# A change to a kernel

A Trainium2 kernel in raw Bass. Each change is traced through the code before it is run; then its result is given, and at the end why.

## The inputs

From the reference program:

~~~python
D_MODEL = 1024
BATCH = 1
SEQ = 1024
DEPTH = 1
DEC_BATCH = 8
DEC_SEQ = 16
PAST_LEN = 128
CHUNK = 64
WINDOW = 128
W_CHUNKS = WINDOW // CHUNK
HEAD_DIM = 64
N_HEADS = D_MODEL // HEAD_DIM
N_KV_HEADS = 4
GROUP = N_HEADS // N_KV_HEADS
Q_DIM = N_HEADS * HEAD_DIM
KV_DIM = N_KV_HEADS * HEAD_DIM
D_CONV = D_MODEL
CONV_W = 3
D_FF = ((8 * D_MODEL // 3 + 255) // 256) * 256
EPS = 1e-6
NEG_INF = -1e30
SCALE = HEAD_DIM ** -0.5
SPLITS = list(np.cumsum([D_CONV, D_CONV, D_CONV, Q_DIM, KV_DIM, KV_DIM, D_MODEL]))
IN_COLS = 3 * D_CONV + Q_DIM + 2 * KV_DIM + 2 * D_MODEL
kernel_name = "hybrid_shortconv_swa_sink_stream_step"
_drawn_inputs = setup_inputs
def setup_inputs(seed: int = 0) -> dict:
    key = jax.random.key(seed)
    ks = jax.random.split(key, 18)
    f32 = jnp.float32
    cache_len = min(WINDOW, PAST_LEN)
    nrm = lambda k, shape, s: jax.random.normal(k, shape, f32) * s
    return {
        "x_prompt": nrm(ks[0], (BATCH, SEQ, D_MODEL), 1.0),
        "x_sample": nrm(ks[1], (DEC_BATCH, DEC_SEQ, D_MODEL), 1.0),
        "state_conv": nrm(ks[2], (DEPTH, DEC_BATCH, CONV_W - 1, D_CONV), 1.0),
        "cache_k": nrm(ks[3], (DEPTH, DEC_BATCH, cache_len, N_KV_HEADS, HEAD_DIM), 1.0),
        "cache_v": nrm(ks[4], (DEPTH, DEC_BATCH, cache_len, N_KV_HEADS, HEAD_DIM), 1.0),
        "norm_mix_w": 1.0 + nrm(ks[5], (DEPTH, D_MODEL), 0.02),
        "w_in": nrm(ks[6], (DEPTH, D_MODEL, IN_COLS), D_MODEL ** -0.5),
        "conv_w": nrm(ks[7], (DEPTH, CONV_W, D_CONV), CONV_W ** -0.5),
        "q_norm_w": 1.0 + nrm(ks[8], (DEPTH, HEAD_DIM), 0.02),
        "k_norm_w": 1.0 + nrm(ks[9], (DEPTH, HEAD_DIM), 0.02),
        "sinks": nrm(ks[10], (DEPTH, N_HEADS), 0.5),
        "w_out": nrm(ks[11], (DEPTH, D_MODEL, D_MODEL), D_MODEL ** -0.5),
        "norm_ffn_w": 1.0 + nrm(ks[12], (DEPTH, D_MODEL), 0.02),
        "w_gate": nrm(ks[13], (DEPTH, D_MODEL, D_FF), D_MODEL ** -0.5),
        "w_up": nrm(ks[14], (DEPTH, D_MODEL, D_FF), D_MODEL ** -0.5),
        "w_down": nrm(ks[15], (DEPTH, D_FF, D_MODEL), D_FF ** -0.5),
    }
def setup_inputs(seed=0):
    import zlib
    import numpy as np
    out = dict(_drawn_inputs(seed))
    spreads = {}
    factors = {'q_norm_w': 8.0, 'sinks': 64.0, 'norm_ffn_w': 4.287}
    for name, (base, spread) in spreads.items():
        noise = np.random.default_rng([zlib.crc32(name.encode()), seed]).standard_normal(out[name].shape)
        drawn = base * np.exp(spread * noise) if base else spread * noise
        out[name] = __import__('jax').numpy.asarray(drawn.astype(out[name].dtype))
    for name, factor in factors.items():
        out[name] = (out[name] * factor).astype(out[name].dtype)
    return out
~~~

## The kernel

This version passes the check below. Parts that the changes do not touch are left out, as marked.

~~~python
from contextlib import ExitStack
import numpy as np
import concourse.bass as bass
from concourse import mybir
F32, F32R, BF16 = mybir.dt.float32, mybir.dt.float32r, mybir.dt.bfloat16
ALU = mybir.AluOpType
ACT = mybir.ActivationFunctionType
AX_X = mybir.AxisListType.X
P = 128
D = 1024
SEQ = 1024
DEC_B, DEC_T = 8, 16
TOK = SEQ + DEC_B * DEC_T
NT = TOK // P
NG = 3
G = TOK // NG
KT = D // P
HD = 64
NH, NKV = D // HD, 4
NV = NKV * HD
D_FF = 2816
FC = 256
NCH = D_FF // FC
# ... lines 24 to 40 left out
STEPS = 8
SLOTS = 3 * STEPS
PASSES = ((0, 0), (0, 1), (1, 0))
DU = 5
PAIRS = 2 * NCH
RING = 8
RAW_PIECES = 4
PASS_TILES = ((0, 2, 1, 3), (4, 6, 5, 7, 8))
# ... lines 49 to 55 stand in the diff
BANK_OF_PROD = (0, 1, 2, 3, 1, 3, 2)
LAST_ROWS = [(0, 0), (0, 1), (0, 2), (0, 3), (1, 0), (1, 1), (1, 2), (1, 3), (0, 4), (1, 4), (0, 5), (1, 5), (0, 6), (1, 6),
             (0, 7), (1, 7), (0, 8), (1, 8)]
LAST_POS = {ht: n for n, ht in enumerate(LAST_ROWS)}
LAST_BASE = 6 * NT
LAST_END = LAST_BASE + 2 * NT
def pair_unit(p, c, m):
    return 33 * p + (m if c == 0 else 3 * c - 1 + m)
def down_unit(p, c):
    return 33 * p + (4 + 3 * c if c < NCH - 1 else 32)
def pair_no(p, c, m):
    return PAIRS * p + 2 * c + m
UNIT = {}
for _p in range(2):
    for _c in range(NCH):
        UNIT[pair_unit(_p, _c, 0)] = (_p, _c, 0)
        UNIT[pair_unit(_p, _c, 1)] = (_p, _c, 1)
        UNIT[down_unit(_p, _c)] = (_p, _c, 2)
UNITS = len(UNIT)
SLOT0, PROD0, ROW0 = [0], [0], [0]
for _r in range(UNITS):
    _p, _c, _m = UNIT[_r]
# ... lines 78 to 84 stand in the diff
    def __init__(self, first, per=0, i=0):
        self.n = first + per * i
        self.slot = first % 2
        self.turn = first // 2 + (per // 2) * i
def build(nc, io):
    ctx = ExitStack()
    with ctx:
        def sb(name, shape, dt=F32):
            return ctx.enter_context(nc.sbuf_tensor(name, shape, dt))
        def sem(name):
            return ctx.enter_context(nc.semaphore(name))
# ... lines 96 to 102 left out
        (xs, xc, [_, xc_f]) = overlay(
            "xs_space", 2 * KT * TOK * 4,
            [("x_hi", [P, KT, TOK], F32R), ("x_lo", [P, KT, TOK], F32R)],
            [("xc_hi", [P, 7, 4, 320], F32R), ("xc_lo", [P, 7, 4, 320], F32R)],
            [("xc_pad", [P, 7, 4, 320], F32), ("xc_full", [P, 7, 4, 320], F32)])
# ... lines 108 to 150 left out
        ident = sb("ident", [P, P])
# ... lines 152 to 164 left out
        rms = sb("rms", [P, NT])
# ... lines 166 to 172 left out
        banks = ctx.enter_context(nc.psum_tensor("banks", [P, 8, 512], F32))
# ... lines 174 to 178 left out
        wbc_in = sem("wbc_in")
        consts_made = sem("consts_made")
        w_hi, w_lo = sem("w_hi_ready"), sem("w_lo_ready")
        sq_done, sd_done, rms_done, xn_ready = sem("sq_done"), sem("sd_done"), sem("rms_done"), sem("xn_ready")
        xw_ready = sem("xw_ready")
        nT_done, norm_hi, norm_lo = sem("nT_done"), sem("norm_hi"), sem("norm_lo")
        gemm_ready = sem("gemm_ready")
        bank_free = [sem(f"bank_free{g}") for g in range(NG)]
        smallT, small_done = sem("smallT"), sem("small_done")
        v_ready, v_half_used, v_done = sem("v_ready"), sem("v_half_used"), sem("v_done")
        k_ms, k_sd, k_rs = sem("k_ms"), sem("k_sd"), sem("k_rs")
        kt_ready, kout_done = sem("kt_ready"), sem("kout_done")
        pads_done, masks_done = sem("pads_done"), sem("masks_done")
        qs_staged, sq_staged, k_step = sem("qs_staged"), sem("sq_staged"), sem("k_step")
        qk_staged, v_staged = sem("qk_staged"), sem("v_staged")
        s0_done, s0_used, rs_ready = sem("s0_done"), sem("s0_used"), sem("rs_ready")
        s1_done, s2_done, s3_done = sem("scores_done"), sem("probsT_done"), sem("pv_done")
        soft_done, exp_done, p_ready = sem("soft_done"), sem("exp_done"), sem("p_ready")
        pt_ready, o_done = sem("pt_ready"), sem("o_done")
        conv_step, sg_used, merged = sem("conv_step"), sem("sg_used"), sem("merged")
# ... lines 199 to 205 stand in the diff
        c11_done, c12_done, c21_done, c22_done = sem("c11_done"), sem("c12_done"), sem("c21_done"), sem("c22_done")
        silu_done, h_mul, h_hi, h_lo = sem("silu_done"), sem("h_mul"), sem("h_hi"), sem("h_lo")
        y_ready, y_free = sem("y_ready"), sem("y_free")
        small_out, y_out = sem("small_out"), sem("y_out")
        kstore_out = sem("kstore_out")
# ... lines 211 to 231 left out
        def ring(n):
            n %= RING
            return ring_o[:, n] if n < 2 else ring_s[:, 0] if n == 2 else ring_w[:, 0] if n == 3 else ring_a[:, n - 4]
# ... lines 235 to 238 left out
        def slot_source(n):
# ... lines 240 to 244 left out
            q = pair_no(p, c, m)
            return {S2_PROD: w_sum(q, 1), A11_PROD: raw_block(r, 0, 0), S3_PROD: raw_block(r, 1, 0), S1_PROD: w_sum(q, 0),
                    A12_PROD: raw_block(r, 0, 1), S4_PROD: w_sum(q, 2), A22_PROD: raw_block(r, 1, 1)}[j]
        def slot_view(n, part):
# ... lines 249 to 264 stand in the diff
            def load(slab, halves_of):
                if not (isinstance(slab.n, int) and slab.n < 2):
                    sp.wait_ge(w_lo, slab.n - 1)
                for dst, src in halves_of:
# ... lines 269 to 272 left out
            def x_tile(t):
                sp.dma_start(X[:, t, :], xp[t] if t < NT - 1 else xsm).then_inc(x_in[t], 16)
# ... lines 275 to 303 left out
            def rows(slab, w, k0, hf):
# ... lines 305 to 354 left out
        def _(gp):
# ... lines 356 to 488 left out
            gp.dma_start(io["new_conv_sample"][0].rearrange("b r c -> (b r) c"), tout[2:2 + 2 * DEC_B, :])\
                .then_inc(small_out, 16)
            for n in range(OUT_SLAB + 1, FFN_SLAB):
                split_lo(Slab(n))
# ... lines 493 to 517 stand in the diff
            def split_hi(slab, *free):
                act.wait_ge(raw_in[slab.slot], 32 * (slab.turn + 1))
                if free:
                    slab_is_done(act, *free)
                act.activation(ws[slab.slot][0][:, :], raw[slab.slot][:, :], ACT.Copy).then_inc(w_hi, 1)
            def norm_squares(ph, t):
                if ph == 0:
# ... lines 525 to 535 stand in the diff
                norm_roots(ph, t, t + 1)
            def norm_hi_part(t):
                for h in range(2):
                    idx = 2 * t + h
                    act.wait_ge(nT_done, idx + 1)
                    src = banks[:, norm_bank(t, h), :].rearrange("p (k c) -> p k c", k=4)
                    act.activation(xs[0][:, 4 * h:4 * h + 4, t * P:(t + 1) * P], src, ACT.Copy).then_inc(norm_hi, 1)
            act.wait_ge(consts_made, 11)
            act.activation(sd[:, 0:1], eps[:, :], ACT.Sqrt).then_inc(sq_done, 1)
            norm_stats(0, 0)
            split_hi(Slab(0))
            norm_stats(0, 1)
            def v_rows(t):
                act.wait_ge(v_ready, t + 1)
                act.activation(V[:, 1 + t, :], banks[:, t % DU, 0:NV], ACT.Copy).then_inc(v_done, 1)
# ... lines 551 to 627 left out
            def unit(i, c, g):
                f = PAIR_FEAT + 10 * i + c
                bank = banks[:, g, 0:G]
# ... lines 631 to 681 left out
            def slot_hi(n):
                r, j = SLOT_OF[n]
                p, c, m = UNIT[r]
                if n >= RING:
                    old, k = SLOT_OF[n - RING]
                    if UNIT[old][2] == 2:
                        act.wait_ge(y_ready, ROW0[old] + len(PASS_TILES[UNIT[old][0]]) * (k // 2 + 1))
                    else:
                        act.wait_ge(f_used, PROD0[old] + k + 1)
                elif n >= 4:
                    act.wait_ge(d_ready, LAST_END)
                elif n == 3:
                    act.wait_ge(w_lo, FFN_SLAB - 1)
                act.wait_ge(f_raw[r % 2], 16 * RAW_PIECES * (r // 2 + 1))
                if m < 2:
                    sums = {S2_PROD: 2, S3_PROD: 3, S1_PROD: 1, S4_PROD: 4}.get(j)
                    if sums is not None:
# ... lines 699 to 712 stand in the diff
                slot_hi(n)
            for t in range(4):
                norm_stats(1, t)
            mix_hi(0)
            mix_hi(1)
            for n in range(4, RING - 1):
                slot_hi(n)
            def product_1(q, p, u):
                act.wait_ge(f_used, u + A11_PROD + 1)
                if q > 0:
                    act.wait_ge(c12_done, q)
                    if q % 2 == 0:
                        act.wait_ge(h_mul, 3 * (q // 2))
                    else:
                        act.wait_ge(u2_done, q)
                act.activation(p1_f[:, 0:HALF[p]], banks[:, 1, 0:HALF[p]], ACT.Copy).then_inc(p1_done, 1)
            def pair(p, c, m):
# ... lines 730 to 732 left out
                for j in range(7):
                    if m == 0 and j == 5:
                        act.wait_ge(f_used, u + A12_PROD + 1)
                        act.activation(g[:, 0, 0:nb], banks[:, 1, 0:nb], ACT.Silu).then_inc(c11_done, 1)
# ... lines 737 to 740 left out
                if m == 0:
                    act.wait_ge(c12_done, q + 1)
                    act.activation(g[:, 0, nb:2 * nb], g[:, 0, nb:2 * nb], ACT.Silu).then_inc(silu_done, 1)
                    act.wait_ge(c22_done, q + 1)
                    act.wait_ge(c21_done, q + 1)
                    act.activation(g[:, 1, 0:2 * nb], g[:, 1, 0:2 * nb], ACT.Silu).then_inc(silu_done, 1)
                else:
                    act.wait_ge(c11_done, q + 1)
                    act.wait_ge(h_mul, 3 * (ci + 1))
                    act.activation(h_act[ci % 2][:, 0, :, 0:2 * nb], g[:, :, 0:2 * nb], ACT.Copy).then_inc(h_hi, 1)
            def down(p, c):
                r = down_unit(p, c)
                n0 = SLOT0[r] + RING - 1
                for j in range(4):
# ... lines 755 to 770 stand in the diff
                down(p, NCH - 1)
        @block.vector
# ... lines 773 to 787 stand in the diff
                    idx = 2 * t + h
                    dve.wait_ge(norm_hi, idx + 1)
                    src = banks[:, norm_bank(t, h), :].rearrange("p (k c) -> p k c", k=4)
                    where = (slice(None), slice(4 * h, 4 * h + 4), slice(t * P, (t + 1) * P))
                    dve.tensor_tensor(xs[1][where], src, xs[0][where].bitcast(F32), ALU.subtract).then_inc(norm_lo, 1)
            dve.wait_ge(wbc_in, 16)
            norm_scale(0, 0)
            norm_scale(0, 1)
            for t in range(NT):
                norm_lo_part(t)
                if t + 2 < NT:
                    norm_scale(0, t + 2)
# ... lines 800 to 858 left out
            def conv(i, jj, g):
                lo, hi = u_parts(g)
                base = 18 * i + 3 * (3 * jj + g)
                dve.wait_ge(bank_free[g], PAIR_FEAT + 10 * i + 4 * jj + 2)
                for k in range(3):
# ... lines 864 to 866 left out
                    parts = [(A[:, jj, lo:hi], U[:, lo + k:hi + k])]
# ... lines 868 to 880 left out
            def unit(i, c, g):
                f = PAIR_FEAT + 10 * i + c
                bank = banks[:, g, 0:G]
# ... lines 884 to 950 left out
            def add_rows(s, hf, x_turn=None):
                for t in range(NT):
# ... lines 953 to 958 left out
                    dve.tensor_tensor(x, banks[:, 3 + t % DU, :], x, ALU.add).then_inc(d_free, 1)
# ... lines 960 to 966 left out
            def weight_sums(r):
# ... lines 968 to 970 left out
                if r >= 3:
                    dve.wait_ge(f_lo, SLOT0[pair_unit(*divmod(q - 2, PAIRS)[:1], (q - 2) % PAIRS // 2, q % 2) + 1])
                elif r == 0:
                    dve.wait_ge(d_ready, LAST_BASE)
                dve.tensor_tensor(w_sum(q, 0), raw_block(r, 1, 0), raw_block(r, 1, 1), ALU.add).then_inc(f_sum, 1)
                dve.wait_ge(f_sum, 4 * q + 1)
                dve.tensor_tensor(w_sum(q, 1), w_sum(q, 0), raw_block(r, 0, 0), ALU.subtract).then_inc(f_sum, 1)
                dve.tensor_tensor(raw_block(r, 1, 0), raw_block(r, 0, 0), raw_block(r, 1, 0), ALU.subtract).then_inc(f_sum, 1)
# ... lines 979 to 999 stand in the diff
                dve.wait_ge(d_ready, LAST_BASE + n + 1)
                dve.wait_ge(d_free, NT * (4 + hf) + t + 1)
                dve.tensor_tensor(x, banks[:, 4 + n % 4, :], x, ALU.add).then_inc(d_free, 1)
            dve.wait_ge(wbc_in, 32)
            weight_sums(0)
            for n in range(len(LAST_ROWS)):
# ... lines 1006 to 1018 stand in the diff
                u, nb = PROD0[r], HALF[p]
                g, u2, u3, tmp = Gt[ci % 2], u2_f[:, 0:nb], u3_f[:, 0:nb], p1_f[:, 0:nb]
                dve.wait_ge(p1_done, q + 1)
                dve.tensor_tensor(u2, banks[:, 0, 0:nb], tmp, ALU.add).then_inc(u2_done, 1)
                dve.wait_ge(f_used, u + S3_PROD + 1)
                dve.wait_ge(u2_done, q + 1)
                dve.tensor_tensor(u3, banks[:, 2, 0:nb], u2, ALU.add).then_inc(u3_done, 1)
                dve.wait_ge(f_used, u + S1_PROD + 1)
                dve.wait_ge(u3_done, q + 1)
                if m == 0:
                    for at, src, w in SECOND[p]:
                        ins = dve.tensor_tensor(g[:, 1, at:at + w], banks[:, 3, src:src + w], u3[:, src:src + w], ALU.add)
                    ins.then_inc(c22_done, 1)
                    dve.wait_ge(f_used, u + S4_PROD + 1)
                    for at, src, w in SECOND[p]:
                        ins = dve.tensor_tensor(g[:, 0, at:at + w], banks[:, 3, src:src + w], u2[:, src:src + w], ALU.add)
                    ins.then_inc(c12_done, 1)
                    dve.wait_ge(f_used, u + A22_PROD + 1)
                    dve.tensor_tensor(g[:, 1, 0:nb], banks[:, 2, 0:nb], u2, ALU.add).then_inc(c21_done, 1)
# ... lines 1038 to 1053 left out
                dve.wait_ge(f_used, u + A22_PROD + 1)
                dve.tensor_tensor(u2, banks[:, 2, 0:nb], u2, ALU.add).then_inc(c21_done, 1)
                dve.wait_ge(c21_done, q + 1)
                dve.tensor_tensor(g[:, 1, 0:nb], u2, g[:, 1, 0:nb], ALU.mult).then_inc(h_mul, 1)
            def h_lo_part(p, c):
# ... lines 1059 to 1061 left out
                dve.tensor_tensor(h[:, 1, :, 0:2 * nb], Gt[ci % 2][:, :, 0:2 * nb], h[:, 0, :, 0:2 * nb].bitcast(F32),
                                  ALU.subtract).then_inc(h_lo, 1)
            def add_row(p, c, hf, k):
                tiles = PASS_TILES[p]
                t = tiles[k]
                n = ROW0[down_unit(p, c)] + len(tiles) * hf + k
                x = X[:, t, hf * 512:(hf + 1) * 512]
                dve.wait_ge(y_ready, n + 1)
                if c == 0:
# ... lines 1071 to 1117 stand in the diff
            def feature_unit(slot, free, g, hooks={}, bank=None):
                bank = g if bank is None else bank
                if free is not None:
                    pe.wait_ge(bank_free[bank], free)
                for kt in range(KT):
                    if kt in hooks:
                        hooks[kt]()
                    for n, (w, x) in enumerate(PASSES):
                        mm = pe.matmul(banks[:, bank, 0:G], ws[slot][w][:, kt * P:(kt + 1) * P],
                                       xs[x][:, kt, g * G:(g + 1) * G],
                                       start=(kt == 0 and n == 0), stop=(kt == KT - 1 and n == 2))
                mm.then_inc(gemm_ready, 1)
            def norm_transpose(t):
                pe.wait_ge(xn_ready, t + 1)
                for h in range(2):
# ... lines 1133 to 1135 left out
                    for k in range(4):
                        kt = 4 * h + k
                        mm = pe.transpose(banks[:, norm_bank(t, h), k * P:(k + 1) * P],
# ... lines 1139 to 1141 left out
            def v_unit(t, half):
                for k in range(KT // 2):
                    for n, (w, x) in enumerate(PASSES):
                        mm = pe.matmul(banks[:, t % DU, 0:NV], xs[x][:, 4 * half + k, t * P:(t + 1) * P],
# ... lines 1146 to 1158 left out
            for t in range(NT):
# ... lines 1160 to 1164 left out
                mm = v_unit(t, 0)
# ... lines 1166 to 1191 left out
            for t in range(2):
                for a in range(2):
                    mm = pe.transpose(banks[:, 6, (2 * t + a) * P:(2 * t + a + 1) * P],
# ... lines 1195 to 1207 left out
            def s1(i, t, u):
# ... lines 1209 to 1211 left out
                if u < 2:
# ... lines 1213 to 1223 left out
                    for jj in range(2):
                        b = 2 * u + jj
                        for n, (q_part, k_part) in enumerate(((q_hi[:, par, b, :], k_hi[:, par, :]),
                                                              (q_hi[:, par, b, :], k_lo[:, :]),
                                                              (q_lo[:, b, :], k_hi[:, par, :]))):
                            for s in range(2):
                                half = slice(HD * s, HD * (s + 1))
                                mm = pe.matmul(scores[:, 2 * s + jj, :], q_part[half], k_part[half],
                                               start=False, stop=(jj == 1 and n == 2), skip_group_check=True)
                else:
                    pe.wait_ge(s0_used, STEPS * i + t + 1)
                    pe.wait_ge(v_staged, STEPS * i + t + 1)
                    off = P - DEC_T - DEC_T * t
                    pe.matmul(scores[:, 0, P:2 * P], halves[:, :], window[:, off:off + P], start=True, stop=False,
                              skip_group_check=True)
                    for k, keys in enumerate((ks[:, par, :], ksmp[:, :])):
                        mm = pe.matmul(scores[:, 0, k * P:(k + 1) * P],
# ... lines 1241 to 1243 left out
            def s2(i, t, u):
                z = SLOTS * i + 3 * t + u
                pe.wait_ge(p_ready, z + 1)
                for k in range(2):
                    for h in range(4 if u < 2 else 1):
                        mm = pe.transpose(banks[:, 5 + k, h * P:(h + 1) * P], Pb[:, (3 * t + u) % 2, h, k * P:(k + 1) * P],
                                          ident[:, :])
                mm.then_inc(s2_done, 1)
            def s3(i, t, u, s0_before=None):
# ... lines 1253 to 1259 left out
                if u < 2:
                    for s in range(2):
                        for k in range(2):
                            for e in range(2):
                                mm = pe.matmul(banks[HD * e:HD * (e + 1), 7, s * P:(s + 1) * P],
                                               vst[:, par, k, HD * s:HD * (s + 1)], PT[:, k, 2 * s + e, :],
                                               start=(k == 0), stop=(k == 1))
                else:
                    for s in range(2):
                        for k, v in enumerate((cv[:, par, s, :, :], vsmp[:, s, :, :])):
                            twice = v.rearrange("p a d -> p (a d)")
                            mm = pe.matmul(banks[:, 7, HD * s:HD * (s + 1)], twice, PT[:, k, 0, HD * s:HD * (s + 1)],
# ... lines 1272 to 1274 left out
            with pe.Fori(0, 2) as i:
# ... lines 1276 to 1292 left out
                for jj in range(2):
                    f = PAIR_FEAT + 10 * i + 8 + jj
                    pe.wait_ge(w_lo, FEAT + f + 1)
                    for g in range(NG):
                        last = {0: lambda: s2(i, STEPS - 1, 2), 4: lambda: s3(i, STEPS - 1, 2)}
# ... lines 1298 to 1305 left out
            for h in range(2):
                pe.wait_ge(bank_free[h], OUT_FEAT)
                for k in range(4):
                    mm = pe.transpose(banks[0:2 + 2 * DEC_B, h, k * P:(k + 1) * P], tails[:, 4 * h + k, :], ident[:, :])
                mm.then_inc(tailsT, 1)
            def row_unit(bank, slot, act_slot, t):
                for k in range(2):
                    for n, (w, x) in enumerate(PASSES):
                        mm = pe.matmul(banks[:, bank, :], acts[act_slot][:, k, x, t * P:(t + 1) * P],
                                       ws[slot][w][:, k * 512:(k + 1) * 512],
                                       start=(k == 0 and n == 0), stop=(k == 1 and n == 2))
                mm.then_inc(d_ready, 1)
            def row_units(slot, s, act_slot):
                for t in range(NT):
                    if t >= DU:
                        pe.wait_ge(d_free, NT * s + t - DU + 1)
                    elif not isinstance(s, int) or s > 0:
                        pe.wait_ge(d_free, NT * (s - 1) + t + (DU if t + DU < NT else 0) + 1)
                    row_unit(3 + t % DU, slot, act_slot, t)
            for c in range(3):
                pe.wait_ge(m_lo, c + 1)
                for hf in range(2):
# ... lines 1328 to 1358 stand in the diff
                nb, bank = HALF[p], BANK_OF_PROD[j]
                for k in range(4):
                    for z, (w, x) in enumerate(PASSES):
                        mm = pe.matmul(banks[:, bank, 0:nb], ring(n)[:, w, k * P:(k + 1) * P],
                                       xc[x][:, X_OF_PROD[j], k, 0:nb], start=(start and k == 0 and z == 0),
                                       stop=(k == 3 and z == 2), skip_group_check=True)
                mm.then_inc(f_used, 1)
# ... lines 1366 to 1405 stand in the diff
                        between[hf]()
# ... lines 1407 to 1418 stand in the diff
_OUTS = [("y_prompt", (1, SEQ, D)), ("y_sample", (DEC_B, DEC_T, D)), ("new_conv_prompt", (1, 1, 2, D)),
         ("new_k_prompt", (1, 1, P, NKV, HD)), ("new_v_prompt", (1, 1, P, NKV, HD)),
         ("new_conv_sample", (1, DEC_B, 2, D)), ("new_k_sample", (1, DEC_B, DEC_T, NKV, HD)),
         ("new_v_sample", (1, DEC_B, DEC_T, NKV, HD))]
# ... lines 1423 to 1436 left out
~~~

## The check

Each version is built for the chip and then run in the instruction-level simulator with its race detector on. The run must end, and the outputs must be finite and agree with the reference within bounds. A version can fail by a data race, a semaphore race, a deadlock, NaN or inf, wrong values, a read of memory that it has not written, or a refusal by the build. The simulator fills memory that was never written with NaN and refuses most reads of bytes that still belong to an earlier tile.

## Change 1, to the kernel above

~~~diff
--- before.py
+++ after.py
@@ -49,7 +49,9 @@
 HALF = (256, 320)
 TILE_COL = {0: 0, 2: P, 1: 2 * P, 3: 3 * P, 4: 0, 6: P, 8: 2 * P, 5: 3 * P, 7: 4 * P}
 SECOND = (((2 * P, 0, 2 * P),), ((3 * P, 0, 2 * P), (2 * P + HD, 2 * P, HD)))
-MIX = ((0, 1, 0, P), (2, 3, P, P), (4, 5, 0, P), (6, 7, P, P), (8, 8, 2 * P, HD))
+MIX = ((0, 1, 0, P, 0), (2, 3, P, P, 0), (8, 8, 2 * P, HD, 4), (4, 5, 0, P, 4), (6, 7, P, P, 4))
+NORM_POS = {t: n for n, t in enumerate((0, 1, 2, 3, 8, 4, 5, 6, 7))}
+TAIL_CHUNK = 3
 B11, B21, B22, T1, T2, T3, T4 = range(7)
 S2_PROD, A11_PROD, S3_PROD, S1_PROD, A12_PROD, S4_PROD, A22_PROD = range(7)
 X_OF_PROD = (T2, B11, T3, T1, B21, B22, T4)
@@ -78,7 +80,17 @@
     SLOT0.append(SLOT0[-1] + (7 if _m < 2 else 4))
     PROD0.append(PROD0[-1] + (7 if _m < 2 else 0))
     ROW0.append(ROW0[-1] + (0 if _m < 2 else 2 * len(PASS_TILES[_p])))
+BORDER = (ROW0[down_unit(0, NCH - 2)], ROW0[down_unit(0, NCH - 1) + 1])
 SLOT_OF = [(r, j) for r in range(UNITS) for j in range(SLOT0[r + 1] - SLOT0[r])]
+def row_bank(n):
+    return n % 4 + (0 if BORDER[0] <= n < BORDER[1] else 4)
+T_POS = {T1: 1, T2: 2, T4: 3, T3: 4}
+COPY_POS = {B11: 1, B22: 2, B21: 3}
+HI_ORDER = (T2, B11, T3, T1, B21, B22, T4)
+HI_POS = {x: n + 1 for n, x in enumerate(HI_ORDER)}
+LO_T_DONE = ({T2: 2, T3: 4, T1: 6, T4: 8}, {T2: 13, T3: 14, T1: 15, T4: 16})
+LO_B_DONE = ({B11: 4, B21: 5, B22: 6, T2: 0, T3: 0, T1: 0, T4: 0},
+             {B11: 17, B21: 18, B22: 19, T2: 10, T3: 11, T1: 12, T4: 13})
 def norm_bank(t, h):
     return 5 + (2 * t + h) % 3
 class Slab:
@@ -199,7 +211,8 @@
         tail_step, tailsT, tout_done = sem("tail_step"), sem("tailsT"), sem("tout_done")
         m_hi, m_lo = sem("m_hi"), sem("m_lo")
         d_ready, d_free = sem("d_ready"), sem("d_free")
-        tr_done, xc_copy, xc_T, xc_hi, xc_lo = sem("tr_done"), sem("xc_copy"), sem("xc_T"), sem("xc_hi_done"), sem("xc_lo_done")
+        tr_done, xc_copy, xc_T, xc_hi = sem("tr_done"), sem("xc_copy"), sem("xc_T"), sem("xc_hi_done")
+        xc_lo_dve, xc_lo_pool = sem("xc_lo_dve"), sem("xc_lo_pool")
         f_raw = [sem("f_raw0"), sem("f_raw1")]
         f_sum, f_hi, f_lo, f_used = sem("f_sum"), sem("f_hi"), sem("f_lo"), sem("f_used")
         p1_done, u2_done, u3_done = sem("p1_done"), sem("u2_done"), sem("u3_done")
@@ -249,16 +262,14 @@
             out = ring(n)[:, part, :]
             return out if UNIT[SLOT_OF[n][0]][2] == 2 else out.rearrange("p (k c) -> p k c", k=4)
         def mix_block(i, which):
-            t0, t1, _, w = MIX[i]
+            t0, t1, _, w, base = MIX[i]
             h = 1 if which in ("B21", "B22") else 0
             odd = which in ("B12", "B22")
             bank, col = (2 * odd + h, 0) if t0 != t1 else (h, HD * odd)
-            return banks[:, bank, :].rearrange("p (k c) -> p k c", k=4)[:, :, col:col + w]
-        def mix_cols(buf, i, first, count):
-            _, _, off, w = MIX[i]
-            if count == 1:
-                return buf[:, first, :, off:off + w]
-            return buf[:, first:first + count, :, off:off + w]
+            return banks[:, base + bank, :].rearrange("p (k c) -> p k c", k=4)[:, :, col:col + w]
+        def mix_cols(buf, i, x):
+            _, _, off, w, _ = MIX[i]
+            return buf[:, x, :, off:off + w]
         block = ctx.enter_context(nc.Block())
         @block.sync
         def _(sp):
@@ -493,25 +504,28 @@
             def slot_lo(n):
                 gp.wait_ge(f_hi, n + 1)
                 gp.tensor_tensor(slot_view(n, 1), slot_source(n), slot_view(n, 0).bitcast(F32), ALU.subtract).then_inc(f_lo, 1)
-            def mix_lo(i):
-                gp.wait_ge(xc_hi, 2 * i + 1)
-                gp.wait_ge(xc_T, 4 * i + 3)
-                gp.tensor_tensor(mix_cols(xc[1], i, 0, 3), mix_cols(xc_f, i, 0, 3), mix_cols(xc[0], i, 0, 3).bitcast(F32),
-                                 ALU.subtract).then_inc(xc_lo, 1)
+            def mix_lo(i, parts):
+                for x in parts:
+                    gp.wait_ge(xc_hi, 7 * i + HI_POS[x])
+                    gp.wait_ge(xc_T, 4 * i + {B11: 1, B21: 0, B22: 4}.get(x, 4))
+                    gp.tensor_tensor(mix_cols(xc[1], i, x), mix_cols(xc_f, i, x), mix_cols(xc[0], i, x).bitcast(F32),
+                                     ALU.subtract).then_inc(xc_lo_pool, 1)
             for n in range(4):
                 slot_lo(n)
-            mix_lo(0)
-            mix_lo(1)
+            mix_lo(0, (B11, B21, B22))
+            mix_lo(1, (B11, B21, B22))
             for n in range(4, RING - 1):
                 slot_lo(n)
             for r in range(UNITS):
                 p, c, m = UNIT[r]
-                for n in range(SLOT0[r] + RING - 1, min(SLOT0[r + 1] + RING - 1, SLOT0[UNITS])):
+                if (p, c, m) == (0, TAIL_CHUNK, 1):
+                    mix_lo(2, (B11, B21, B22))
+                for j, n in enumerate(range(SLOT0[r] + RING - 1, min(SLOT0[r + 1] + RING - 1, SLOT0[UNITS]))):
                     slot_lo(n)
-                    if p == 0 and m == 2 and c == NCH - 2 and n == SLOT0[r] + RING - 1:
-                        mix_lo(2)
-                        mix_lo(3)
-                        mix_lo(4)
+                    if (p, c, m) == (0, NCH - 2, 2) and j == 0:
+                        mix_lo(3, (T2, T3, T1, T4, B11, B21, B22))
+                    if (p, c, m) == (0, NCH - 2, 2) and j == 2:
+                        mix_lo(4, (B11, B21, B22))
             gp.wait_ge(small_out, 64)
         @block.scalar
         def _(act):
@@ -525,11 +539,11 @@
                     act.wait_ge(x_in[t], 16)
                 else:
                     act.wait_ge(d_free, LAST_BASE + LAST_POS[1, t] + 1)
-                act.wait_ge(sq_done, (NT + 6) * ph + t + 1)
-                scratch = scratch_p[:, :] if ph == 0 else junk[:, :] if t < 4 else xn_f[:, 0, :]
+                act.wait_ge(sq_done, (NT + 6) * ph + (NORM_POS[t] if ph else t) + 1)
+                scratch = scratch_p[:, :] if ph == 0 else junk[:, :] if t < 4 else xn_f[:, 1, :]
                 act.activation(scratch, X[:, t, :], ACT.Square, accum_out=ss[:, t:t + 1]).then_inc(sq_done, 1)
             def norm_roots(ph, t0, t1):
-                act.wait_ge(sq_done, (NT + 6) * ph + t1 + 1)
+                act.wait_ge(sq_done, (NT + 6) * ph + (NORM_POS[t1 - 1] + 1 if ph else t1) + 1)
                 act.activation(sd[:, t0:t1], ss[:, t0:t1], ACT.Sqrt, bias=eps[:, :], scale=1.0 / D).then_inc(sd_done, t1 - t0)
             def norm_stats(ph, t):
                 norm_squares(ph, t)
@@ -699,14 +713,23 @@
                         act.wait_ge(f_sum, 4 * pair_no(p, c, m) + sums)
                 act.activation(slot_view(n, 0), slot_source(n), ACT.Copy).then_inc(f_hi, 1)
             def mix_hi(i):
-                t0, t1, _, _ = MIX[i]
-                act.wait_ge(tr_done, 2 * (t1 + 1))
-                for x, name in ((B11, "B11"), (B21, "B21"), (B22, "B22")):
-                    act.activation(mix_cols(xc_f, i, x, 1), mix_block(i, name), ACT.Copy).then_inc(xc_copy, 1)
-                act.wait_ge(xc_copy, 3 * i + 3)
-                act.activation(mix_cols(xc[0], i, 0, 3), mix_cols(xc_f, i, 0, 3), ACT.Copy).then_inc(xc_hi, 1)
-                act.wait_ge(xc_T, 4 * i + 4)
-                act.activation(mix_cols(xc[0], i, 3, 4), mix_cols(xc_f, i, 3, 4), ACT.Copy).then_inc(xc_hi, 1)
+                def copy(x, name):
+                    act.activation(mix_cols(xc_f, i, x), mix_block(i, name), ACT.Copy).then_inc(xc_copy, 1)
+                act.wait_ge(tr_done, 2 * (NORM_POS[MIX[i][1]] + 1))
+                if i == 3:
+                    act.wait_ge(f_used, PROD0[pair_unit(0, NCH - 1, 1) + 1])
+                copy(B11, "B11")
+                copy(B22, "B22")
+                if i != 2:
+                    copy(B21, "B21")
+                for x in HI_ORDER:
+                    if x == T3 and i == 2:
+                        copy(B21, "B21")
+                    if x in T_POS:
+                        act.wait_ge(xc_T, 4 * i + T_POS[x])
+                    else:
+                        act.wait_ge(xc_copy, 3 * i + COPY_POS[x])
+                    act.activation(mix_cols(xc[0], i, x), mix_cols(xc_f, i, x), ACT.Copy).then_inc(xc_hi, 1)
             act.wait_ge(w_lo, FFN_SLAB)
             act.wait_ge(m_lo, 4)
             for n in range(4):
@@ -755,16 +778,20 @@
                     if n0 + j < SLOT0[UNITS]:
                         slot_hi(n0 + j)
                     if p == 0 and c == NCH - 2 and j == 0:
-                        mix_hi(2)
                         mix_hi(3)
+                    if p == 0 and c == NCH - 2 and j == 2:
                         mix_hi(4)
             for p in range(2):
                 for c in range(NCH):
                     pair(p, c, 0)
-                    if p == 0 and 2 <= c < 7:
-                        norm_squares(1, c + 2)
-                    if p == 0 and c == 7:
-                        norm_roots(1, 4, NT)
+                    if p == 0 and c == TAIL_CHUNK - 1:
+                        norm_stats(1, NT - 1)
+                    if p == 0 and c == TAIL_CHUNK:
+                        mix_hi(2)
+                    if p == 0 and TAIL_CHUNK < c <= TAIL_CHUNK + 4:
+                        norm_squares(1, c - TAIL_CHUNK + 3)
+                    if p == 0 and c == TAIL_CHUNK + 5:
+                        norm_roots(1, 4, NT - 1)
                     pair(p, c, 1)
                     if c >= 1:
                         down(p, c - 1)
@@ -773,15 +800,16 @@
         def _(dve):
             def norm_scale(ph, t):
                 xn, wbc = ((xn_p, wbc_p), (xn_f, wbc_f))[ph]
-                q = NT * ph + t
+                pos = NORM_POS[t] if ph else t
+                q = NT * ph + pos
                 dve.wait_ge(sd_done, q + 1)
                 dve.reciprocal(rms[:, t:t + 1], sd[:, t:t + 1]).then_inc(rms_done, 1)
                 if ph == 0 and t >= 2:
                     dve.wait_ge(nT_done, 2 * (t - 1))
-                if ph == 1 and t >= 2:
-                    dve.wait_ge(tr_done, 2 * (t - 1))
+                if ph == 1 and pos >= 2:
+                    dve.wait_ge(tr_done, 2 * (pos - 1))
                 dve.wait_ge(rms_done, q + 1)
-                dve.scalar_tensor_tensor(out=xn[:, t % 2, :], in0=X[:, t, :], scalar=rms[:, t:t + 1], in1=wbc[:, :],
+                dve.scalar_tensor_tensor(out=xn[:, pos % 2, :], in0=X[:, t, :], scalar=rms[:, t:t + 1], in1=wbc[:, :],
                                          op0=ALU.mult, op1=ALU.mult).then_inc(xn_ready, 1)
             def norm_lo_part(t):
                 for h in range(2):
@@ -979,21 +1007,22 @@
                 dve.wait_ge(f_sum, 4 * q + 2)
                 dve.tensor_tensor(w_sum(q, 2), raw_block(r, 0, 1), w_sum(q, 1), ALU.subtract).then_inc(f_sum, 1)
             def mix(i):
-                dve.wait_ge(xc_copy, 3 * i + 3)
-                dve.tensor_tensor(mix_cols(xc_f, i, T1, 1), mix_block(i, "B12"), mix_cols(xc_f, i, B11, 1), ALU.subtract)\
-                    .then_inc(xc_T, 1)
-                dve.tensor_tensor(mix_cols(xc_f, i, T3, 1), mix_cols(xc_f, i, B22, 1), mix_block(i, "B12"), ALU.subtract)\
-                    .then_inc(xc_T, 1)
-                dve.wait_ge(xc_T, 4 * i + 1)
-                dve.tensor_tensor(mix_cols(xc_f, i, T2, 1), mix_cols(xc_f, i, B22, 1), mix_cols(xc_f, i, T1, 1), ALU.subtract)\
-                    .then_inc(xc_T, 1)
-                dve.wait_ge(xc_T, 4 * i + 3)
-                dve.tensor_tensor(mix_cols(xc_f, i, T4, 1), mix_block(i, "B21"), mix_cols(xc_f, i, T2, 1), ALU.subtract)\
-                    .then_inc(xc_T, 1)
-            def mix_lo(i):
-                dve.wait_ge(xc_hi, 2 * i + 2)
-                dve.tensor_tensor(mix_cols(xc[1], i, 3, 4), mix_cols(xc_f, i, 3, 4), mix_cols(xc[0], i, 3, 4).bitcast(F32),
-                                  ALU.subtract).then_inc(xc_lo, 1)
+                def step(x, a, b):
+                    dve.tensor_tensor(mix_cols(xc_f, i, x), a, b, ALU.subtract).then_inc(xc_T, 1)
+                dve.wait_ge(xc_copy, 3 * i + COPY_POS[B11])
+                step(T1, mix_block(i, "B12"), mix_cols(xc_f, i, B11))
+                dve.wait_ge(xc_copy, 3 * i + COPY_POS[B22])
+                dve.wait_ge(xc_T, 4 * i + T_POS[T1])
+                step(T2, mix_block(i, "B22"), mix_cols(xc_f, i, T1))
+                dve.wait_ge(xc_copy, 3 * i + COPY_POS[B21])
+                dve.wait_ge(xc_T, 4 * i + T_POS[T2])
+                step(T4, mix_block(i, "B21"), mix_cols(xc_f, i, T2))
+                step(T3, mix_cols(xc_f, i, B22), mix_block(i, "B12"))
+            def mix_lo(i, x):
+                dve.wait_ge(xc_hi, 7 * i + HI_POS[x])
+                dve.wait_ge(xc_T, 4 * i + 4)
+                dve.tensor_tensor(mix_cols(xc[1], i, x), mix_cols(xc_f, i, x), mix_cols(xc[0], i, x).bitcast(F32),
+                                  ALU.subtract).then_inc(xc_lo_dve, 1)
             def last_add(n):
                 hf, t = LAST_ROWS[n]
                 x = X[:, t, hf * 512:(hf + 1) * 512]
@@ -1006,13 +1035,17 @@
                 last_add(n)
                 if 5 <= n < 9:
                     norm_scale(1, n - 5)
-                if n == 10:
+                if n == 8:
                     mix(0)
-                if n == 13:
-                    mix_lo(0)
+                if n == 9:
+                    mix_lo(0, T2)
+                if n == 11:
                     mix(1)
-                if n == 15:
-                    mix_lo(1)
+                if n == 12:
+                    mix_lo(1, T2)
+                if 13 <= n < 16:
+                    for i in range(2):
+                        mix_lo(i, (T3, T1, T4)[n - 13])
             weight_sums(1)
             def pair(p, c, m):
                 r, q, ci = pair_unit(p, c, m), pair_no(p, c, m), NCH * p + c
@@ -1071,47 +1104,50 @@
                     dve.wait_ge(d_free, LAST_BASE + LAST_POS[hf, t] + 1)
                 else:
                     dve.wait_ge(y_free, ROW0[down_unit(p, c - 1)] + len(tiles) * hf + k + 1)
-                dve.tensor_tensor(x, banks[:, 4 + n % 4, :], x, ALU.add).then_inc(y_free, 1)
+                dve.tensor_tensor(x, banks[:, row_bank(n), :], x, ALU.add).then_inc(y_free, 1)
             def sums_ahead(r):
                 if r + 2 < UNITS and UNIT[r + 2][2] < 2:
                     weight_sums(r + 2)
             for p in range(2):
                 last = NCH - 1
                 for c in range(NCH):
+                    border = p == 0 and c == last
+                    if p == 0 and c == TAIL_CHUNK:
+                        norm_scale(1, NT - 1)
+                    if border:
+                        norm_scale(1, 4)
+                        norm_scale(1, 5)
                     pair(p, c, 0)
                     sums_ahead(pair_unit(p, c, 0))
-                    if p == 0 and c == last:
-                        norm_scale(1, 4)
-                        norm_scale(1, 5)
+                    if p == 0 and c == TAIL_CHUNK:
+                        mix(2)
+                        for x in (T2, T3, T1, T4):
+                            mix_lo(2, x)
+                    if border:
+                        norm_scale(1, 6)
+                        norm_scale(1, 7)
                     if c == 1:
                         h_lo_part(p, 0)
                     pair(p, c, 1)
                     sums_ahead(pair_unit(p, c, 1))
                     if c == 0:
                         continue
-                    if p == 0 and c == last:
-                        mix(2)
+                    if border:
+                        mix(3)
                     for hf in range(2):
                         for k in range(len(PASS_TILES[p])):
                             add_row(p, c - 1, hf, k)
                             if hf == 0 and k == 1:
                                 h_lo_part(p, c)
-                            if p == 0 and c == last and hf == 0 and k >= 2:
-                                norm_scale(1, 4 + k)
-                            if p == 0 and c == last and hf == 1 and k == 0:
-                                mix_lo(2)
-                                mix(3)
-                            if p == 0 and c == last and hf == 1 and k == 1:
-                                norm_scale(1, 8)
-                            if p == 0 and c == last and hf == 1 and k == 3:
-                                mix_lo(3)
-                                mix(4)
+                        if border and hf == 0:
+                            mix(4)
+                            mix_lo(4, T2)
                     sums_ahead(down_unit(p, c - 1))
                 for hf in range(2):
                     for k in range(len(PASS_TILES[p])):
                         add_row(p, last, hf, k)
-                        if p == 0 and hf == 0 and k == 1:
-                            mix_lo(4)
+                        if p == 0 and hf == 0 and k < 3:
+                            mix_lo(4, (T3, T1, T4)[k])
                 sums_ahead(down_unit(p, last))
         @block.tensor
         def _(pe):
@@ -1328,31 +1364,31 @@
                     pe.wait_ge(w_lo, OUT_SLAB + 2 * c + hf + 1)
                     row_units(hf, 2 * c + hf, c % 2)
             pe.wait_ge(m_lo, 4)
+            def mix_is_read(i):
+                pe.wait_ge(xc_copy, 3 * i + 3)
+                pe.wait_ge(xc_T, 4 * i + 4)
             def mix_transposes(i):
-                t0, t1, _, _ = MIX[i]
-                pe.wait_ge(xc_copy, 3 * i)
-                pe.wait_ge(xc_T, 4 * i)
-                if i == 2:
-                    pe.wait_ge(u2_done, PAIRS)
-                    pe.wait_ge(c11_done, PAIRS)
-                    pe.wait_ge(c12_done, PAIRS)
-                    pe.wait_ge(c21_done, PAIRS)
+                t0, t1, _, _, base = MIX[i]
+                if i in (1, 4):
+                    mix_is_read(i - 1)
+                elif i:
+                    pe.wait_ge(y_free, ROW0[down_unit(0, (TAIL_CHUNK if i == 2 else NCH - 1) - 2) + 1])
                 for t in sorted({t0, t1}):
-                    pe.wait_ge(xn_ready, NT + t + 1)
+                    pe.wait_ge(xn_ready, NT + NORM_POS[t] + 1)
                     for h in range(2):
                         for k in range(4):
                             kt = 4 * h + k
-                            mm = pe.transpose(banks[:, 2 * (t - t0) + h, k * P:(k + 1) * P],
-                                              xn_f[:, t % 2, kt * P:(kt + 1) * P], ident[:, :])
+                            mm = pe.transpose(banks[:, base + 2 * (t - t0) + h, k * P:(k + 1) * P],
+                                              xn_f[:, NORM_POS[t] % 2, kt * P:(kt + 1) * P], ident[:, :])
                         mm.then_inc(tr_done, 1)
             for n, (hf, t) in enumerate(LAST_ROWS):
                 if n in (0, 4):
                     pe.wait_ge(w_lo, OUT_SLAB + 7 + (n > 0))
                 pe.wait_ge(d_free, (52, 53, 54, 54)[n] if n < 4 else LAST_BASE + n - 3)
                 row_unit(4 + n % 4, hf, 1, t)
-                if n == 10:
+                if n == 9:
                     mix_transposes(0)
-                if n == 13:
+                if n == 12:
                     mix_transposes(1)
             def product(p, q, n, j, start):
                 pe.wait_ge(f_lo, n + 1)
@@ -1366,40 +1402,59 @@
             def pair(p, c, m):
                 r, q = pair_unit(p, c, m), pair_no(p, c, m)
                 n = SLOT0[r]
-                if c == 0 and m == 0:
-                    pe.wait_ge(xc_lo, 2 * (2, 5)[p])
+                first = c == 0 and m == 0
+                def x_is_mixed(j):
+                    if first:
+                        x = X_OF_PROD[j]
+                        pe.wait_ge(xc_lo_dve, LO_T_DONE[p].get(x, 0))
+                        pe.wait_ge(xc_lo_pool, LO_B_DONE[p][x])
+                        if p == 1 and j < 4:
+                            pe.wait_ge(y_free, BORDER[1] - 3 + j)
+                if first and p == 1:
+                    mix_is_read(4)
+                x_is_mixed(S2_PROD)
                 if q > 0:
                     pe.wait_ge(u2_done, q)
                 product(p, q, n, S2_PROD, True)
+                x_is_mixed(A11_PROD)
                 if q > 0:
                     pe.wait_ge(c11_done, q)
                 product(p, q, n + 1, A11_PROD, True)
+                x_is_mixed(S3_PROD)
                 if q > 0:
                     pe.wait_ge(c21_done, q)
                 product(p, q, n + 2, S3_PROD, True)
+                x_is_mixed(S1_PROD)
                 if q > 0:
                     pe.wait_ge(c12_done, q)
                 product(p, q, n + 3, S1_PROD, True)
+                x_is_mixed(A12_PROD)
                 pe.wait_ge(p1_done, q + 1)
                 product(p, q, n + 4, A12_PROD, False)
+                x_is_mixed(S4_PROD)
                 pe.wait_ge(c22_done, q + 1)
                 product(p, q, n + 5, S4_PROD, False)
+                x_is_mixed(A22_PROD)
                 pe.wait_ge(u3_done, q + 1)
                 product(p, q, n + 6, A22_PROD, False)
             def down(p, c, between={}):
                 r, ci = down_unit(p, c), NCH * p + c
                 tiles = PASS_TILES[p]
                 pe.wait_ge(h_lo, ci + 1)
+                if (p, c) == (0, TAIL_CHUNK - 1):
+                    mix_is_read(2)
                 for hf in range(2):
                     pe.wait_ge(f_lo, SLOT0[r] + 2 * hf + 2)
                     for z, t in enumerate(tiles):
                         n = ROW0[r] + len(tiles) * hf + z
-                        if n >= 4:
+                        if BORDER[0] <= n < BORDER[0] + 4:
+                            pe.wait_ge((u2_done, c11_done, c21_done, c12_done)[n % 4], PAIRS)
+                        elif n >= 4:
                             pe.wait_ge(y_free, n - 3)
                         for k in range(2):
                             for o, (w, x) in enumerate(PASSES):
                                 rows = h_act[ci % 2][:, x, k, TILE_COL[t]:TILE_COL[t] + P]
-                                mm = pe.matmul(banks[:, 4 + n % 4, :], rows, ring(SLOT0[r] + 2 * hf + k)[:, w, :],
+                                mm = pe.matmul(banks[:, row_bank(n), :], rows, ring(SLOT0[r] + 2 * hf + k)[:, w, :],
                                                start=(k == 0 and o == 0), stop=(k == 1 and o == 2))
                         mm.then_inc(y_ready, 1)
                     if hf in between:
@@ -1407,12 +1462,13 @@
             for p in range(2):
                 for c in range(NCH):
                     pair(p, c, 0)
+                    if p == 0 and c == TAIL_CHUNK:
+                        mix_transposes(2)
+                    if p == 0 and c == NCH - 1:
+                        mix_transposes(3)
                     pair(p, c, 1)
-                    if p == 0 and c == NCH - 1:
-                        mix_transposes(2)
-                        down(p, c - 1, {0: lambda: mix_transposes(3), 1: lambda: mix_transposes(4)})
-                    elif c >= 1:
-                        down(p, c - 1)
+                    if c >= 1:
+                        down(p, c - 1, {0: lambda: mix_transposes(4)} if p == 0 and c == NCH - 1 else {})
                 down(p, NCH - 1)
 _INS = ["x_prompt", "x_sample", "state_conv", "cache_k", "cache_v", "norm_mix_w", "w_in", "conv_w", "q_norm_w",
         "k_norm_w", "sinks", "w_out", "norm_ffn_w", "w_gate", "w_up", "w_down"]
~~~

### Trace

**Step 1. Hunks in order.**
- Constants: `MIX` gains a PSUM base and is reordered, with tile 8 as mix 2. `NORM_POS` and `TAIL_CHUNK = 3` are new. `BORDER`, `row_bank` and the position tables are new.
- Semaphores: `xc_lo` splits into `xc_lo_dve` and `xc_lo_pool`.
- `mix_block` and `mix_cols`: base bank added, one block per call.
- Pool: `mix_lo(i, parts)`. Mix 2 goes at unit (0,3,1), mixes 3 and 4 at (0,9,2).
- Scalar: norm waits by `NORM_POS`, scratch `xn_f[:, 1, :]`, per-block `mix_hi`. `mix_hi(3)` sits in down(0,9) at j = 0, `mix_hi(4)` at j = 2, and `mix_hi(2)` at chunk 3.
- Vector: `norm_scale`, `mix`, `mix_lo`, `row_bank`, and new placement at the last rows, chunk 3 and the border.
- Tensor: `mix_is_read`, `mix_transposes` with base banks, waits per product in `pair`, border waits in `down`, and `mix_transposes(4)` between the halves of down(0,9).

**Step 2. Norm counters.** Phase 1 of `sq_done` starts from 16. Tiles 0 to 3 bring it to 20. Tile 8 (position 4) waits 15+4+1 = 20 and its root waits 21. Tiles 4 to 7 run at chunks 4 to 7, and `norm_roots(1, 4, 8)` waits 15+9+1 = 25 = 16+9. `sd_done` runs 13, 14, 18, and position 5 needs 15. These agree.
Could the scratch in `xn_f[:, 1, :]` hit a live tile? Slot 1 last held position 3, and the scalar engine has already passed `tr_done` ≥ 8 in `mix_hi(1)`. Position 5 is written there only after `sd_done` ≥ 15, so after all squares.

**Step 3. Transposes.** `tr_done` goes 4, 8, 10 (tile 8 alone), 14, 18. `mix_hi` waits 4, 8, 10, 14, 18. The vector writer at position 6 waits 10 and at position 7 waits 12, which the first tile of `mix_transposes(3)` gives. The tensor engine reaches that right after pair(0,10,0), with positions 5 and 6 scaled before that pair. No cycle there.

**Step 4. Lo buffer over `xc_full`.** The overlay puts `xc_full` on the bytes of `xc_lo`, so each lo write destroys its source. Are all readers finished? B11 is read by T1 (`xc_T` ≥ 4i+1), B21 by no vector step, B22 by T3 (4i+4), and the T blocks wait 4i+4. The hi copy is covered by `HI_POS`. Closed.
Lo counts: vector 2, 4, 6, 8, then 12 after mix 2, then 13 to 16 for mix 4. Pool 6, 9, 16, then 17, 18, 19. Both tables match.

**Step 5. PSUM banks.** For a two-tile mix, B11, B21, B12, B22 lie in base+0, 1, 2, 3. The vector engine reads bank +2 after the B11 copy, +3 after the B22 copy and +1 after the B21 copy, so it never shares a bank with the scalar read. For mix 2 both odd parts share banks 4 and 5. The B21 copy waits behind `xc_T` ≥ 4i+2, and T4 waits for that copy, so bank 5 has one reader at a time.
Border rows: `BORDER` = (72, 88). Rows 72 to 75 take banks 0 to 3 and wait on `u2_done`, `c11_done`, `c21_done`, `c12_done` at 22, the waits that free those banks. Pass 1 products 0 to 3 wait `y_free` ≥ 85 to 88, which frees rows 84 to 87 in banks 0 to 3. Mix 3 uses banks 4 to 7 after `y_free` ≥ 72. These are ordered.

**Step 6. Chunk 3.** The tensor engine runs pair(0,3,0), `mix_transposes(2)`, pair(0,3,1), then down(0,2) behind `mix_is_read(2)`. The scalar engine runs `mix_hi(2)` after its pair(0,3,0), and the vector engine runs `mix(2)` there too. Tile 8 writes columns 256 to 319 while pass 0 reads 0 to 255. This completes.

**Step 7. Border on the scalar engine.** Can `mix_hi(4)` at j = 2 be reached? down(0,9) is unit 4+27 = 31, and unit 32 is down(0,10). Each has 4 slots. `n0 = SLOT0[r] + RING - 1` = SLOT0[31]+7, so:
- j = 0: `slot_hi` on (32, 3), then `mix_hi(3)`; `xc_copy` becomes 12.
- j = 1: slot SLOT0[33] = (33, 0), the `S2_PROD` slot of pair(1,0,0). Its old slot is (31, 0), which needs the first four `y_ready` rows, and those come.
- The same call then meets `sums` = 2 and `act.wait_ge(f_sum, 4 * pair_no(p, c, m) + sums)`, with pair_no(1,0,0) = 22: a wait for 90.

`weight_sums` increments `f_sum` four times per pair, so pairs 0 to 21 leave it at 88. The wait needs `weight_sums(33)`.

**Step 8. Who issues `weight_sums(33)`?** `sums_ahead(r)` works on r+2, so only r = 31 gives it: `sums_ahead(down_unit(p, c - 1))` at c = 10. The calls for 29 and 30 look at units 31 and 32, both down units, and do nothing. The call for 31 stands after the whole `for hf` loop of rows.
Inside that loop the new code has `if border and hf == 0: mix(4); mix_lo(4, T2)`. `mix(4)` first waits `xc_copy` ≥ 3·4+1 = 13. `xc_copy` stands at 12, and the thirteenth increment is `copy(B11, "B11")` of `mix_hi(4)`, at j = 2 behind the blocked j = 1.

**Step 9. Is it a true cycle?** The scalar engine waits for `f_sum` = 90, from a vector instruction behind `mix(4)`. The vector engine waits for `xc_copy` = 13, from a scalar instruction behind that wait. Every printed increment of these two semaphores is on those engines. The old code ran all three late `mix_hi` calls at j = 0, before the (33, 0) slot, so it had no such edge. The tensor engine can finish `mix_transposes(4)`, but it supplies neither increment. Pool stops at `f_hi` for the same slot. Nothing depends on timing.

**Step 10. Weighing.** Steps 2 to 6 found no race, wrong count or unwritten read before the border. The two-engine cycle of steps 7 to 9 occurs on every schedule, near the end of pass 0. Left-out lines inside `pair` and `weight_sums` could matter with another source of `f_sum`, which would upset the counts 4q+1 and 4q+2. The forecast is a hang.

Verdict before the run: it deadlocks (chance of passing: 3 in 100).

### Result

The version deadlocked.

~~~text
DeadlockException: Deadlock detected!
simulate(): machine quiescent with 44 timeline(s) still parked — deadlock:
  core 0 I-16200: parked on SemWait { wait: SyncWait { sync_type: semaphore, id: 192, ant_name: Some("y_free"), wait_mode: sem_ge_imm, wait_value: Some(77), wait_reg: None }, receive_overhead_ns: 29 }
  core 0 I-16219:
~~~

## Trying a fix

Steps 7 to 9 found this. `y_free` ≥ 77 fits row 80 in `down(0, 10)`; the vector engine stopped at 76 in `mix(4)`. The message is then cut. `mix_hi(4)` must precede the (33, 0) slot; moving it to j = 0 keeps the vector placement.

~~~diff
--- before.py
+++ after.py
@@ -780,5 +780,4 @@
                     if p == 0 and c == NCH - 2 and j == 0:
                         mix_hi(3)
-                    if p == 0 and c == NCH - 2 and j == 2:
                         mix_hi(4)
             for p in range(2):
~~~

All unit 31 slots are converted before j = 0, so the tensor engine can reach `mix_transposes(4)` and raise `tr_done` to 18. `mix_hi(4)` then feeds `mix(4)`, and the vector engine goes on to `weight_sums(33)` and 90. Pool still takes mix 4 at j = 2, after that wait clears, and no count changes. The remaining risk is a second fault in pass 1, which the hang hid, or buffer sharing in left-out lines. Chance of passing: 88 in 100.

The patched version passed the check.

The run confirms that the cycle is gone and that the check finds no fault in pass 1 behind it; the patched version was not run on a chip. The patch cures it. The "must precede" of the try is too strong: by the printed waits, issuing `weight_sums(33)` before `mix(4)` would also break the cycle. The loads of unit 33 stand in left-out lines. The patch gives up the split of `mix_hi(3)` and `mix_hi(4)` around slots (33, 0) and (33, 1), which now stand behind mix 4's transposes.

## Why change 1 failed

The rule comes from the code: each engine meets its waits in program order, so two engines hang when each holds the other's increment behind its own wait. Before the change all late `mix_hi` calls stood at j = 0, ahead of slot (33, 0). A chip would hang too (not run); the Trainium skill's page "Debugging Trainium Hangs" lists unsatisfiable semaphore waits as a cause.

The trace in hindsight. The forecast of a deadlock was right. Steps 7 and 8 decided it, and step 9 closed the cycle. Step 2 takes the start value 16 of `sq_done` from increments partly left out, and step 9 speaks only of printed increments of `f_sum` and `xc_copy`. The pass of the patched version settles both doubts for the simulator.

To carry over. When work is split into finer pieces along one engine's queue, list the waits that now stand between the pieces. For each, check that its producer is not queued, directly or through a further engine, behind a wait for a later piece.
